# A change to a kernel

A Trainium2 kernel in raw Bass. Each change is traced through the code before it is run; then its result is given, and at the end why.

## The inputs

From the reference program:

~~~python
D_MODEL = 1024
BATCH = 1
SEQ = 512
DEPTH = 1
N_Q_HEADS = 16
N_KV_HEADS = 4
HEAD_DIM = 64
WINDOW = 128
ATTN_BLOCK = WINDOW
SSD_EXPAND = 2
D_INNER = SSD_EXPAND * D_MODEL
SSD_HEAD_DIM = 64
N_SSD_HEADS = D_INNER // SSD_HEAD_DIM
N_SSD_GROUPS = 4
D_STATE = 128
SSD_CONV = 4
CHUNK = 128
D_FF = 2816
FFN_CONV = 3
EPS = 1e-5
NEG = -1e30
Q_DIM = N_Q_HEADS * HEAD_DIM
KV_DIM = N_KV_HEADS * HEAD_DIM
BC_DIM = N_SSD_GROUPS * D_STATE
XBC_DIM = D_INNER + 2 * BC_DIM
IN_SPLITS = (Q_DIM, KV_DIM, KV_DIM, D_INNER, XBC_DIM, N_SSD_HEADS, D_MODEL, D_MODEL)
IN_DIM = sum(IN_SPLITS)
kernel_name = "hybrid_swa_sink_ssd_convffn"
_drawn_inputs = setup_inputs
def setup_inputs(seed: int = 0) -> dict:
    key = jax.random.key(seed)
    ks = jax.random.split(key, 24)
    f32 = jnp.float32
    nrm = lambda k, shape, scale: jax.random.normal(k, shape, f32) * scale
    dt0 = jnp.exp(jax.random.uniform(ks[9], (DEPTH, N_SSD_HEADS), f32,
                                     jnp.log(0.001), jnp.log(0.1)))
    return {
        "x": nrm(ks[0], (BATCH, SEQ, D_MODEL), 1.0),
        "norm1_w": 1.0 + nrm(ks[1], (DEPTH, D_MODEL), 0.02),
        "w_in": nrm(ks[2], (DEPTH, D_MODEL, IN_DIM), D_MODEL ** -0.5),
        "b_gate": nrm(ks[3], (DEPTH, 2 * D_MODEL), 0.02),
        "attn_sinks": nrm(ks[4], (DEPTH, N_Q_HEADS), 0.5),
        "w_attn_o": nrm(ks[5], (DEPTH, Q_DIM, D_MODEL), Q_DIM ** -0.5),
        "ssd_conv_w": nrm(ks[6], (DEPTH, SSD_CONV, XBC_DIM), SSD_CONV ** -0.5),
        "ssd_conv_b": nrm(ks[7], (DEPTH, XBC_DIM), 0.02),
        "dt_bias": dt0 + jnp.log(-jnp.expm1(-dt0)),
        "a_log": jnp.log(jax.random.uniform(ks[10], (DEPTH, N_SSD_HEADS), f32, 1.0, 16.0)),
        "d_skip": 1.0 + nrm(ks[11], (DEPTH, N_SSD_HEADS), 0.02),
        "ssd_norm_w": 1.0 + nrm(ks[12], (DEPTH, D_INNER), 0.02),
        "w_ssd_o": nrm(ks[13], (DEPTH, D_INNER, D_MODEL), D_INNER ** -0.5),
        "w_out": nrm(ks[14], (DEPTH, D_MODEL, D_MODEL), D_MODEL ** -0.5),
        "norm2_w": 1.0 + nrm(ks[15], (DEPTH, D_MODEL), 0.02),
        "w_up": nrm(ks[16], (DEPTH, D_MODEL, 2 * D_FF), D_MODEL ** -0.5),
        "ffn_conv_w": nrm(ks[17], (DEPTH, FFN_CONV, 2 * D_FF), FFN_CONV ** -0.5),
        "ffn_conv_b": nrm(ks[18], (DEPTH, 2 * D_FF), 0.02),
        "w_down": nrm(ks[19], (DEPTH, D_FF, D_MODEL), D_FF ** -0.5),
        "final_norm_w": 1.0 + nrm(ks[20], (D_MODEL,), 0.02),
    }
def setup_inputs(seed=0):
    import zlib
    import numpy as np
    out = dict(_drawn_inputs(seed))
    spreads = {}
    factors = {'norm1_w': 3.161,
     'b_gate': 8.0,
     'attn_sinks': 28.496,
     'ssd_conv_b': 3.838,
     'd_skip': 62.704,
     'ssd_norm_w': 5.556,
     'norm2_w': 4.27,
     'ffn_conv_b': 4.311,
     'final_norm_w': 8.709}
    for name, (base, spread) in spreads.items():
        noise = np.random.default_rng([zlib.crc32(name.encode()), seed]).standard_normal(out[name].shape)
        drawn = base * np.exp(spread * noise) if base else spread * noise
        out[name] = __import__('jax').numpy.asarray(drawn.astype(out[name].dtype))
    for name, factor in factors.items():
        out[name] = (out[name] * factor).astype(out[name].dtype)
    return out
~~~

## The kernel

This version passes the check below. Parts that the changes do not touch are left out, as marked.

~~~python
import concourse.bass as bass
from concourse import mybir
from contextlib import ExitStack
F32 = mybir.dt.float32
F32R = mybir.dt.float32r
I32 = mybir.dt.int32
ALU = mybir.AluOpType
ACT = mybir.ActivationFunctionType
AX = mybir.AxisListType
P = 128
SEQ, D = 512, 1024
NT = SEQ // P
KT = D // P
HQ, HKV, HD = 16, 4, 64
GQ = HQ // HKV
DI = 2 * D
NH, NG, NS = 32, 4, 128
HG = NH // NG
TG = DI // NG // P
XBC = DI + 2 * NG * NS
FF = 2816
FT = FF // P
EPS = 1e-5
NEG = -1e30
Q0 = 0
K0 = Q0 + HQ * HD
V0 = K0 + HKV * HD
Z0 = V0 + HKV * HD
X0 = Z0 + DI
B0 = X0 + DI
# ... lines 31 to 33 left out
CH = 2048
VW = HKV * HD + NH
CHUNKS = [("vd", 0), ("vd", 1), ("k", 0)] + [("q", i) for i in range(4)]
# ... lines 37 to 43 left out
SO_BANK = (0, 2, 4, 0)
# ... lines 45 to 47 left out
AT = {ch: n for n, ch in enumerate(CHUNKS)}
UP0 = AT[("up", 0)]
UP_LOOP = (1, FT // 2 - 1)
def is_loop(kind, i):
    return kind == "up" and UP_LOOP[0] <= i // 2 < UP_LOOP[1]
def opens_loop(kind, i):
    return kind == "up" and i == 2 * UP_LOOP[0]
FORM_B = ("vd", "out", "down")
DONE = {}
_n = 0
for _c, (_kind, _i) in enumerate(CHUNKS):
    for _p in range(4 if _kind in FORM_B else 2):
        _n += 1
        DONE[_c, _p] = _n
# ... lines 62 to 66 left out
N_ATT = NT * HKV
N_SSD = NG * NT
SLOTS = {"PE": 2, "ACT": 3, "DVE": 3, "POOL": 1}
ATT_STAGES = (
# ... lines 71 to 74 left out
SSD_STAGES = (
# ... lines 76 to 80 left out
RIDES = {}
def ride(engine, slot, what, n):
    RIDES.setdefault((engine, slot), []).append((n, what))
def first_unit(n):
    if n < N_SSD // 2:
        return 2 * AT[("ga", 0)] + 2.125 * n
    return 2 * AT[("xs", 6)] - 1 + 1.875 * (n - N_SSD // 2)
# ... lines 88 to 93 left out
for _g in range(NG):
    _n = _g * NT + NT - 1
    _u = int(first_unit(_n)) + 4
    _last = _g == NG - 1
    _u += 0 if _last else 1
    ride("PE", 2 * _u - 1, "sum_features", _n)
    ride("PE", 2 * _u + (3 if _last else 5), "spread_rms", _n)
    for _k in range(TG + 2):
        _at = _u + (min(_k, 1) if _last else _k + (_k > 0))
        ride("ACT", 3 * _at + 2, "group_norm", (_g, _k))
        ride("DVE", 3 * _at + (4 if not _last and _k == 0 else 2), "group_norm", (_g, _k))
_u = 2 * AT[("q", 1)] + 1
ride("PE", 2 * _u + 1, "cumulated_decay", -2)
# ... lines 107 to 111 left out
def rides_at(engine, c, u, slot=0):
    return sorted(RIDES.get((engine, SLOTS[engine] * (2 * c + u) + slot), []),
                  key=lambda r: r[0] if isinstance(r[0], int) else r[0][0] * NT + NT - 1.5)
def att_step(n):
    return 2 * (n // 8) + n % 2, (n % 8) // 2
def hybrid_layer(nc, x, norm1_w, w_in, b_gate, attn_sinks, w_attn_o, ssd_conv_w, ssd_conv_b, dt_bias,
# ... lines 118 to 120 left out
    with ctx:
        base = 16512
        def sb(name, shape, kb, dt=F32):
            return nc.alloc_sbuf_tensor_at(name, shape, dt, offset=base + int(kb * 1024))
# ... lines 125 to 133 left out
        bc = sb("bc", [P, 2 * NG, SEQ], 144)
        qT = sb("qT", [P, 8, SEQ], 160)
        a_hi = sb("a_hi", [P, 8, SEQ], 160, F32R)
        a_lo = sb("a_lo", [P, 8, SEQ], 96, F32R)
        kT = sb("kT", [P, 2, SEQ], 176)
        v = sb("v", [P, NT, HKV * HD], 180)
        cacc = sb("conv_acc", [P, 2, SEQ], 184)
        cth = sb("conv_tanh", [P, 2, SEQ], 188)
# ... lines 142 to 149 left out
        S = sb("scores", [P, 2, GQ, P], 128)
        Pr = sb("probs", [P, 2, GQ, P], 132)
        pt = sb("probs_t", [P, GQ, P], 136)
        ptc = sb("probs_t_cur", [P, 2, GQ, P], 138)
        ptp_of = [sb(f"probs_t_prev{i}", [P, GQ, P], o) for i, o in enumerate((142, 203.5))]
        ag_of = [sb(f"decay{i}", [P, 3, HG, P], o) for i, o in enumerate((128, 160))]
        xc_of = [sb(f"xdt{i}", [P, SEQ], o) for i, o in enumerate((140, 172))]
# ... lines 157 to 195 left out
        PS = ctx.enter_context(nc.psum_tensor("banks", [P, 8, 512], F32))
        NX = XBC // P
        PARAM_SIZES = (5 * NX, 4 * FT + 32, 4 * FT)
        CW = lambda k, t: cwh[:, k * NX + t:k * NX + t + 1]
        CB = lambda t: cwh[:, 4 * NX + t:4 * NX + t + 1]
        bg0 = 4 * FT
        snw = pcol[:, 1, bg0 + 16:bg0 + 32]
        def FW(k, j, f):
            if j:
                return fwh[:, k, bass.ds(f, 1)]
            return pcol[:, 1 + k // 2, bass.ds((k % 2) * 2 * FT + f, 1)]
# ... lines 207 to 217 left out
        acs_d = nc.dram_tensor("acs_scratch", [NH, SEQ], F32, kind="Internal").ap()
        mixa_d = nc.dram_tensor("mixa_scratch", [KT, P, SEQ], F32, kind="Internal").ap()
        gs_d = nc.dram_tensor("gs_scratch", [KT, P, SEQ], F32, kind="Internal").ap()
        PARAM_ROWS = [
# ... lines 222 to 233 left out
        def sem(name):
            return ctx.enter_context(nc.semaphore(name))
# ... lines 236 to 255 left out
        a_sc, a_cur, a_sel, a_max, a_m, a_nm, a_exp, a_es, a_den, a_rd, a_pr = [sem("att_" + s) for s in (
            "scores", "cur", "selected", "max", "m", "negm", "exp", "sink", "den", "rden", "probs")]
        a_df = sem("att_sinkdiff")
        a_tp, a_pt, a_ptc, a_ptp, a_pv, a_oh, a_ol = [sem("att_" + s) for s in (
# ... lines 260 to 278 left out
        def down_tiles(i):
            sizes = (3, 3, 4, 4, 4, 4)
            kc = i % 6
            return sum(sizes[:kc]), sizes[kc]
        def chunk_dmas(c):
            kind, i = CHUNKS[c]
            slot = raw[:, c % 2, :]
            def cols(w, k0, nk, c0, nc_):
                return w[k0 * P:(k0 + nk) * P, c0:c0 + nc_].rearrange("(t p) n -> p t n", p=P)
            a = slot.rearrange("p (t n) -> p t n", t=KT)
            b = slot.rearrange("p (t n) -> p t n", t=4)
            if kind == "k":
                return [(a, cols(win, 0, KT, K0, 256))]
            if kind == "q":
                res = []
                for u in range(2):
                    t = 2 * i + u
                    G, j = t // GQ, t % GQ
                    for hh in range(2):
                        c0 = Q0 + ((2 * G + hh) * GQ + j) * HD
                        res.append((a[:, :, u * P + hh * HD:u * P + (hh + 1) * HD], cols(win, 0, KT, c0, HD)))
                return res
            if kind == "vd":
                s = slot[:, 0:4 * VW].rearrange("p (t n) -> p t n", t=4)
                return [(s[:, :, 0:HKV * HD], cols(win, 4 * i, 4, V0, HKV * HD)),
                        (s[:, :, HKV * HD:VW], cols(win, 4 * i, 4, DT0, NH))]
            c0 = {"bc": B0, "xs": X0, "z": Z0, "ga": GA0, "gs": GS0}.get(kind)
            if c0 is not None:
                return [(a, cols(win, 0, KT, c0 + 256 * i, 256))]
            if kind == "ao":
                res = []
                for G in range(2):
                    for hh in range(2):
                        r0 = (2 * G + hh) * GQ * HD
                        src = w_attn_o[0][r0:r0 + GQ * HD, 256 * i:256 * i + 256].rearrange("(j d) n -> d j n", d=HD)
                        res.append((a[hh * HD:(hh + 1) * HD, G * GQ:(G + 1) * GQ, :], src))
                return res
            if kind == "so":
# ... lines 317 to 325 left out
        def tiles_in(c):
            kind, i = CHUNKS[c]
            if kind == "vd":
                return 4, VW
            if kind == "down":
                return down_tiles(i)[1], 512
            return (4, 512) if kind == "out" else (KT, 256)
        def halves(c):
            n, w = tiles_in(c)
            return (0, (n // 2) * w), ((n // 2) * w, n * w)
# ... lines 336 to 341 left out
        def first_pair(it):
            return isinstance(it, int) and it == 0
        def tile_of(buf, f):
            return buf[:, f, :] if isinstance(f, int) else buf[:, bass.ds(f, 1), :].rearrange("p one l -> p (one l)")
        block = ctx.enter_context(nc.Block())
        @block.sync
        def _(eng):
            def load_up(it, j):
                c = UP0 + j
                slot = raw[:, c % 2, :].rearrange("p (t n) -> p t n", t=KT)
                eng.wait_ge(w_split, 4 * it + 2 * (c - 1))
                src = w_up[0][:, bass.ds(256 * it + j * FF, 256)].rearrange("(t p) n -> p t n", p=P)
                eng.dma_start(slot, src).then_inc(w_in_slot[c % 2], 16)
            for c in range(len(CHUNKS)):
# ... lines 356 to 359 left out
                if is_loop(*CHUNKS[c]):
                    continue
                for t in ((0, 1), (2, 3))[c] if c < 2 else ():
                    eng.dma_start(xnat[:, t, :], x[0, t * P:(t + 1) * P, :]).then_inc(x_in[t], 16)
                    if t == 0:
# ... lines 365 to 381 left out
            for t in range(NT):
                for nh in range(2) if t == NT - 1 else (slice(0, 2),):
                    eng.wait_ge(f_out, 2 * t + (1 if nh == 0 else 2))
                    cols = slice(0, D) if t < NT - 1 else slice(nh * 512, nh * 512 + 512)
                    eng.dma_start(out[0, t * P:(t + 1) * P, cols], fo[:, t, cols]).then_inc(f_st, 16)
            eng.wait_ge(f_st, 16 * (NT + 1))
        @block.gpsimd
        def _(eng):
            n = [0]
            def made(ins):
                n[0] += 1
                ins.then_inc(consts, 1)
# ... lines 394 to 413 left out
            for c, (kind, i) in enumerate(CHUNKS):
                if kind == "so" and i[1] == 1:
                    if i[0] == 0:
                        eng.wait_ge(c_out, 24)
                    for j in range(2):
                        f = 2 * i[0] + j
                        if i[0] == 0:
                            eng.wait_ge(ao_sp[j], 16 * 4)
                            eng.wait_ge(gs_sp[j], 16 * 4)
                        else:
                            eng.wait_ge(so_lo, 2 * (i[0] - 1) + j + 1)
                        eng.dma_start(cacc[:, j, :], mixa_d[f]).then_inc(so_in[j], 16)
                        eng.dma_start(cth[:, j, :], gs_d[f]).then_inc(so_in[j], 16)
                for u in range(2):
# ... lines 428 to 433 left out
                    for n, what in rides_at("POOL", c, u):
                        if what == "probs_t_prev":
# ... lines 436 to 438 left out
                            eng.tensor_tensor(ptp_of[n % 2][:, :, :], pt[:, :, :],
                                              mprevT[:, :].unsqueeze(1).broadcast_to([P, GQ, P]),
                                              ALU.mult).then_inc(a_ptp, 1)
                        elif what == "mask_cb":
# ... lines 443 to 463 left out
        def _(eng):
            A = nc.scalar
            def split(c, pairs=0):
                eng.wait_ge(w_in_slot[c % 2], 16 * pairs + loads_before[c])
                if c >= 2:
                    eng.wait_ge(gemm_done, 4 * pairs + DONE[c - 2])
                for lo_, hi_ in halves(c):
                    A.activation(whi[:, c % 2, lo_:hi_], raw[:, c % 2, lo_:hi_], ACT.Copy).then_inc(w_rounded, 1)
            def norm_square(t, k, src, scratch, total, root):
                if k:
                    eng.wait_ge(n_sq, k)
                A.activation(scratch, src[:, t, :], ACT.Square, accum_out=total[:, t:t + 1]).then_inc(n_sq, 1)
                eng.wait_ge(n_sq, k + 1)
                A.activation(root[:, t:t + 1], total[:, t:t + 1], ACT.Sqrt, bias=epsc, scale=1.0 / D).then_inc(n_sd, 1)
            def norm_round(t, k, hi):
                for hf in range(2):
                    eng.wait_ge(n_tp, 2 * k + hf + 1)
                    A.activation(hi[:, hf * KT // 2:(hf + 1) * KT // 2, t * P:(t + 1) * P],
                                 PS[:, 4 + 2 * (t % 2) + hf, :].rearrange("p (k l) -> p k l", l=P),
                                 ACT.Copy).then_inc(n_hi, 1)
            def rides(c, u, slot):
                for n, what in rides_at("ACT", c, u, slot):
# ... lines 486 to 492 left out
                    elif what == "own_scores":
                        eng.wait_ge(a_sc, n + 1)
                        if n >= 2:
                            eng.wait_ge(a_exp, GQ * (n - 1))
                        sv = PS[:, 2 + 2 * (n % 2):4 + 2 * (n % 2), :].rearrange("p b (j s) -> p (b j) s", j=2)
                        A.activation(S[:, n % 2, :, :], sv[:, :, P:2 * P], ACT.Copy).then_inc(a_cur, 1)
                    elif what == "exponentials":
                        eng.wait_ge(a_nm, n + 1)
                        if n >= 2:
                            eng.wait_ge(a_tp, n - 1)
                        for j in range(GQ):
                            A.activation(Pr[:, n % 2, j, :], S[:, n % 2, j, :], ACT.Exp, bias=nm[:, n % 2, j:j + 1],
                                         accum_out=rsum[:, n % 2, j:j + 1]).then_inc(a_exp, 1)
                        eng.wait_ge(a_df, n + 1)
                        A.activation(es[:, n % 2, :], es[:, n % 2, :], ACT.Exp).then_inc(a_es, 1)
                    elif what == "probs_t_out":
                        eng.wait_ge(a_tp, n + 1)
                        if n:
                            eng.wait_ge(a_ptc, n)
                            eng.wait_ge(a_ptp, n)
                        A.activation(pt[:, :, :], PS[:, 6, :].rearrange("p (j q) -> p j q", j=GQ),
                                     ACT.Copy).then_inc(a_pt, 1)
                    elif what == "attended_hi":
# ... lines 516 to 518 left out
                        eng.wait_ge(a_pv, n // 2 + 1)
                        A.activation(a_hi[:, (g // 2) * GQ:(g // 2) * GQ + GQ, b * P:(b + 1) * P],
                                     PS[:, 7, :].rearrange("p (j q) -> p j q", j=GQ),
                                     ACT.Copy).then_inc(a_oh, 1)
                    elif what == "load_decay":
# ... lines 524 to 534 left out
                    elif what in ("clamp_0", "clamp_1"):
                        a_ = ag_of[n // 8][:, n % 3, :, :]
                        late = int(what == "clamp_1")
                        if late == 0:
                            eng.wait_ge(d_ab[n % 3], 16 * (n // 3 + 1))
                        for hd in range(4 * late, 4 * late + 4):
                            col = (n % NT) * NH + HG * (n // NT) + hd
                            ins = A.activation(a_[:, hd, :], a_[:, hd, :], ACT.Relu, bias=acs[:, col:col + 1],
# ... lines 543 to 548 left out
                    elif what == "load_start_decay":
                        g, cc = n // NT, n % NT
                        if n:
                            eng.wait_ge(d_y, n)
                        for hh in range(2):
                            src = acs_d[HG * g:HG * g + HG, cc * P:(cc + 1) * P].rearrange("(i two) l -> two i l", two=2)[hh]
                            eng.dma_start(e2[hh * HD:(hh + 1) * HD, :, :],
                                          src.unsqueeze(0).broadcast_to([HD, TG, P])).then_inc(d_e2, 16)
                    elif what == "bc_out":
                        eng.wait_ge(d_bc, n + 1)
# ... lines 559 to 581 left out
            def up_unit(it, j, u):
# ... lines 583 to 585 left out
                if not first_pair(it):
                    eng.wait_ge(u_lo if j else u_mul, 2 * it + (u - 1))
                A.activation(dst, PS[:, b, :], ACT.Identity, bias=FW(3, j, 2 * it + u),
                             scale=FW(2, j, 2 * it + u)).then_inc(u_acc, 1)
# ... lines 590 to 606 left out
            for c, (kind, i) in enumerate(CHUNKS):
# ... lines 608 to 617 left out
                for u in range(2):
                    rides(c, u, 0)
                    if kind in ("k", "q"):
                        eng.wait_ge(gemm_done, DONE[c, u])
                        if kind == "k":
                            A.activation(kT[:, u, :], PS[:, u, :], ACT.Copy).then_inc(qk_ready, 1)
                        else:
                            A.activation(qT[:, 2 * i + u, :], PS[:, u, :], ACT.Copy,
                                         scale=HD ** -0.5).then_inc(qk_ready, 1)
                    elif kind in ("bc", "xs"):
                        t = 2 * i + u + (16 if kind == "bc" else 0)
                        eng.wait_ge(gemm_done, DONE[c, u])
                        if k_conv == 0:
# ... lines 631 to 702 left out
        def _(eng):
            V = nc.vector
            def bcast(cols, n, width):
                return cols.unsqueeze(2).broadcast_to([P, n, width])
            def split(c, pairs=0):
                if c == 2:
                    eng.wait_ge(w_split, 4)
                for k, (lo_, hi_) in enumerate(halves(c)):
                    eng.wait_ge(w_rounded, 4 * pairs + (2 * c + k + 1))
                    V.tensor_tensor(wlo[:, c % 2, lo_:hi_], raw[:, c % 2, lo_:hi_], f32(whi[:, c % 2, lo_:hi_]),
                                    ALU.subtract).then_inc(w_split, 1)
            def norm_scale(t, k, src, root, inv, dst, row):
                eng.wait_ge(n_sd, k + 1)
                V.reciprocal(inv[:, t:t + 1], root[:, t:t + 1]).then_inc(n_rs, 1)
                eng.wait_ge(n_rs, k + 1)
                if t == 0:
                    eng.wait_ge(n2_in if k else n1_in, 16)
                if k >= 2:
                    eng.wait_ge(n_tp, 2 * (k - 1))
                V.scalar_tensor_tensor(out=dst[:, t % 2, :], in0=src[:, t, :], scalar=inv[:, t:t + 1], in1=row[:, :],
                                       op0=ALU.mult, op1=ALU.mult).then_inc(n_sc, 1)
            def norm_lo(t, k, hi, lo):
                for hf in range(2):
                    eng.wait_ge(n_hi, 2 * k + hf + 1)
                    part = (slice(0, P), slice(hf * KT // 2, (hf + 1) * KT // 2), slice(t * P, (t + 1) * P))
                    V.tensor_tensor(lo[part], PS[:, 4 + 2 * (t % 2) + hf, :].rearrange("p (k l) -> p k l", l=P),
                                    f32(hi[part]), ALU.subtract).then_inc(n_lo, 1)
            def final_tile(t):
                if t == 0:
                    eng.wait_ge(fnw_in, 16)
                eng.wait_ge(f_sd, t + 1)
                V.reciprocal(frs[:, t:t + 1], fsd[:, t:t + 1]).then_inc(f_rs, 1)
                eng.wait_ge(f_rs, t + 1)
                for nh in range(2):
                    half_ = slice(nh * 512, nh * 512 + 512)
                    V.scalar_tensor_tensor(out=fo[:, t, half_], in0=h[:, t, half_], scalar=frs[:, t:t + 1],
                                           in1=fnw[:, half_], op0=ALU.mult, op1=ALU.mult).then_inc(f_out, 1)
            n_yo = n_yx = n_stm = 0
            def rides(c, u, slot):
                nonlocal n_yo, n_yx, n_stm
                for n, what in rides_at("DVE", c, u, slot):
                    if what == "group_norm":
                        gg, part = n
                        f = TG * gg + part - 1
                        if part == 0:
# ... lines 748 to 750 left out
                            V.reciprocal(grs, gsd).then_inc(g_rs, 1)
                        else:
                            if part <= TG:
                                eng.wait_ge(g_bc, gg + 1)
# ... lines 755 to 776 left out
                    elif what == "mask_and_max":
                        g, b_ = att_step(n)
                        k = n % 2
                        snk_ = snk[:, GQ * g:GQ * g + GQ]
                        eng.wait_ge(a_cur, n + 1)
                        if b_:
                            prev = PS[:, 2 + 2 * k:4 + 2 * k, :].rearrange("p b (j s) -> p (b j) s", j=2)[:, :, 0:P]
                        else:
                            prev = negt[:, :].unsqueeze(1).broadcast_to([P, GQ, P])
                        V.copy_predicated(S[:, k, :, :], mprev[:, :].unsqueeze(1).broadcast_to([P, GQ, P]),
                                          prev).then_inc(a_sel, 1)
                        eng.wait_ge(a_sel, n + 1)
                        V.tensor_reduce(mx[:, k, :], S[:, k, :, :], AX.X, ALU.max).then_inc(a_max, 1)
                        eng.wait_ge(a_max, n + 1)
                        V.tensor_tensor(m_[:, k, :], mx[:, k, :], snk_, ALU.max).then_inc(a_m, 1)
                        eng.wait_ge(a_m, n + 1)
                        V.tensor_scalar(nm[:, k, :], m_[:, k, :], -1.0, None, ALU.mult).then_inc(a_nm, 1)
                        V.tensor_tensor(es[:, k, :], snk_, m_[:, k, :], ALU.subtract).then_inc(a_df, 1)
                    elif what == "probabilities":
                        k = n % 2
                        eng.wait_ge(a_exp, GQ * (n + 1))
                        eng.wait_ge(a_es, n + 1)
                        V.tensor_tensor(den[:, k, :], rsum[:, k, :], es[:, k, :], ALU.add).then_inc(a_den, 1)
                        eng.wait_ge(a_den, n + 1)
                        V.reciprocal(rden[:, k, :], den[:, k, :]).then_inc(a_rd, 1)
                        eng.wait_ge(a_rd, n + 1)
                        V.tensor_tensor(Pr[:, k, :, :], Pr[:, k, :, :], bcast(rden[:, k, :], GQ, P),
                                        ALU.mult).then_inc(a_pr, 1)
                    elif what == "probs_t_own":
                        eng.wait_ge(a_pt, n + 1)
                        if n >= 2:
                            eng.wait_ge(a_pv, n // 2)
                        V.tensor_tensor(ptc[:, n % 2, :, :], pt[:, :, :], tri[:, :].unsqueeze(1).broadcast_to([P, GQ, P]),
                                        ALU.mult).then_inc(a_ptc, 1)
                    elif what == "attended_lo":
                        if n % 2 == 0:
                            continue
                        g, b_ = att_step(n)
                        tl = slice((g // 2) * GQ, (g // 2) * GQ + GQ)
                        tok = slice(b_ * P, (b_ + 1) * P)
                        eng.wait_ge(a_oh, n // 2 + 1)
                        V.tensor_tensor(a_lo[:, tl, tok], PS[:, 7, :].rearrange("p (j q) -> p j q", j=GQ),
                                        f32(a_hi[:, tl, tok]), ALU.subtract).then_inc(a_ol, 1)
                    elif what == "x_dt":
# ... lines 821 to 824 left out
                        V.tensor_tensor(xc[:, :].rearrange("p (h q) -> p h q", h=HG), xv,
                                        bcast(dt[:, cc, hs], HG, HD), ALU.mult).then_inc(d_xc, 1)
                        if n == 0:
                            eng.wait_ge(d_ddt, 1)
                        V.tensor_tensor(xcd[:, :].rearrange("p (h q) -> p h q", h=HG), xv,
                                        bcast(ddt[:, cc, hs], HG, HD), ALU.mult).then_inc(d_xcd, 1)
                    elif what == "decayed_cb":
                        eng.wait_ge(d_cbm, n + 1)
                        eng.wait_ge(d_exp, n + 1)
                        V.tensor_tensor(ag, ag, bncb[:, P:2 * P].unsqueeze(1).broadcast_to([P, HG, P]), ALU.mult).then_inc(d_m, 1)
                    elif what == "new_state":
# ... lines 836 to 839 left out
                        elif cc < NT - 1:
                            if n == 1:
                                eng.wait_ge(d_cd, 1)
                            V.tensor_tensor(sv, sv, bcast(cdec[:, cc, hs], HG, HD), ALU.mult).then_inc(d_stm, 1)
                            n_stm += 1
                            eng.wait_ge(d_stm, n_stm)
                            V.tensor_tensor(st[:, :], st[:, :], PS[:, 6, :], ALU.add).then_inc(d_stp, 1)
                    elif what == "gated_y":
# ... lines 848 to 854 left out
                        if cc:
# ... lines 856 to 863 left out
                            V.tensor_tensor(yv, yv, dg, ALU.add).then_inc(d_yd, 1)
                        else:
                            eng.wait_ge(d_e2x, n + 1)
                            V.tensor_tensor(yv, xsv, dg, ALU.add).then_inc(d_yd, 1)
# ... lines 868 to 894 left out
            for c, (kind, i) in enumerate(CHUNKS):
# ... lines 896 to 905 left out
                if kind == "vd" and i == 1:
                    for t in range(NT):
                        eng.wait_ge(gemm_done, DONE[c, t])
                        V.tensor_copy(v[:, t, :], PS[:, t, 0:HKV * HD]).then_inc(v_ready, 1)
                        if t == 0:
                            eng.wait_ge(params_in, 16 * len(PARAM_ROWS))
                        V.tensor_tensor(dtr[:, t, :], PS[:, t, HKV * HD:VW], dtb[:, :],
                                        ALU.add).then_inc(v_ready, 1)
                    eng.wait_ge(pcols_t, 3)
# ... lines 915 to 919 left out
                    for k in range(4):
                        o = (k % 2) * 2 * FT + FT
                        V.tensor_scalar(fwh[:, k, :], pcol[:, 1 + k // 2, o:o + FT], 0.5, None, ALU.mult).then_inc(pcols, 1)
                    for hh in range(2):
                        V.tensor_copy(dsk[hh * HD:(hh + 1) * HD, :], dskb[hh * HD:(hh + 1) * HD, hh:NH:2]).then_inc(pcols, 1)
                    X = dtr[:, :, :].rearrange("p t h -> p (t h)")
                    e, z, w, pl, r, q_ = (s_[:, :] for s_ in sp)
                    eng.wait_ge(v_ready, 2 * NT)
                    V.tensor_scalar(q_, X, -1.0, None, ALU.mult).then_inc(spd, 1)
                    eng.wait_ge(spd, 1)
                    V.tensor_tensor(e, X, q_, ALU.max).then_inc(spc, 1)
                    eng.wait_ge(spa, 2)
                    def chained(ins):
                        nonlocal n_sp
                        n_sp += 1
                        ins.then_inc(spd, 1)
                        eng.wait_ge(spd, n_sp + 1)
# ... lines 937 to 944 left out
                    chained(V.scalar_tensor_tensor(out=pl, in0=z, scalar=2.0, in1=pl, op0=ALU.mult, op1=ALU.mult))
                    chained(V.tensor_scalar(r, X, 0.0, None, ALU.max))
                    chained(V.tensor_tensor(dt[:, :, :].rearrange("p t h -> p (t h)"), r, pl, ALU.add))
                    V.scalar_tensor_tensor(out=q_.rearrange("p (t h) -> p t h", t=NT), in0=dt[:, :, :], scalar=-1.0,
                                           in1=nA[:, :].unsqueeze(1).broadcast_to([P, NT, NH]),
                                           op0=ALU.mult, op1=ALU.mult).then_inc(da_ready, 1)
                if kind == "down" and i == 9:
                    eng.wait_ge(f_sq, NT)
                    V.tensor_scalar(fhb, fhs, 1.0 / D, EPS, ALU.mult, ALU.add).then_inc(f_bias, 1)
                if kind in FORM_B and kind != "vd":
                    add, nh, last = (h_add, i // 2, i % 2 == 1) if kind == "out" else (dn_add, i // 6, i % 6 == 5)
                    if last:
                        for t in range(NT):
                            eng.wait_ge(gemm_done, DONE[c, t])
                            if kind == "out" and nh == 0 and t == 0:
                                eng.wait_ge(h_in, 16)
                            hv = h[:, t, nh * 512:nh * 512 + 512]
                            V.tensor_tensor(hv, hv, PS[:, (4, 0)[nh] + t, :], ALU.add).then_inc(add, 1)
                            if kind == "out" and nh == 1:
                                if t == NT - 1:
                                    norm_scale(t, NT + t, h, hsd, hrs, hsc, n2row)
                                    split(c + 2)
                                if t:
                                    norm_lo(t - 1, NT + t - 1, hn_hi, hn_lo)
                                if t < NT - 1:
                                    norm_scale(t, NT + t, h, hsd, hrs, hsc, n2row)
                                if t == NT - 2:
                                    split(c + 1)
                            if kind == "down" and nh == 1 and t:
                                final_tile(t - 1)
                        if kind == "out" and nh == 1:
                            norm_lo(NT - 1, 2 * NT - 1, hn_hi, hn_lo)
                    continue
                for u in range(2):
                    rides(c, u, 0)
                    if kind not in ("bc", "xs"):
                        rides(c, u, 1)
                    b = PS[:, u, :]
                    if kind in ("bc", "xs"):
                        t = 2 * i + u + (16 if kind == "bc" else 0)
                        acc = cacc[:, u, :]
                        eng.wait_ge(c_acc, k_conv + 1)
                        for back in (1, 2, 3):
                            if back > 1:
                                eng.wait_ge(c_tap, 3 * k_conv + back - 1)
                            V.scalar_tensor_tensor(out=acc[:, back:SEQ], in0=b[:, 0:SEQ - back], scalar=CW(3 - back, t),
                                                   in1=acc[:, back:SEQ], op0=ALU.mult, op1=ALU.add).then_inc(c_tap, 1)
                        rides(c, u, 1)
                        eng.wait_ge(c_tanh, k_conv + 1)
                        dst = bc[:, t - 16, :] if kind == "bc" else xs[:, t, :]
                        V.scalar_tensor_tensor(out=dst, in0=cth[:, u, :], scalar=1.0, in1=acc,
                                               op0=ALU.add, op1=ALU.mult).then_inc(c_out, 1)
                        k_conv += 1
                    elif kind == "z":
                        eng.wait_ge(z_tanh, k_z + 1)
                        if k_z == 0:
                            eng.wait_ge(acs_out, 16)
                        V.scalar_tensor_tensor(out=sz[:, 2 * i + u, :], in0=cth[:, u, :], scalar=1.0, in1=b,
                                               op0=ALU.add, op1=ALU.mult).then_inc(z_out, 1)
                        k_z += 1
                    elif kind == "ao":
                        eng.wait_ge(gemm_done, DONE[c, u])
                        eng.wait_ge(g_tanh, 2 * i + u + 1)
                        if i:
                            eng.wait_ge(ao_sp[u], 16 * i)
                        V.scalar_tensor_tensor(out=cacc[:, u, :], in0=cth[:, u, :], scalar=1.0, in1=b,
                                               op0=ALU.add, op1=ALU.mult).then_inc(ao_out, 1)
                    elif kind == "so" and i[1] == 1:
                        f = 2 * i[0] + u
                        eng.wait_ge(gemm_done, DONE[c, u])
                        eng.wait_ge(so_in[u], 32 * (i[0] + 1))
                        V.scalar_tensor_tensor(out=cth[:, u, :], in0=cth[:, u, :], scalar=1.0,
                                               in1=PS[:, SO_BANK[i[0]] + u, :], op0=ALU.add, op1=ALU.mult).then_inc(so_g, 1)
                        eng.wait_ge(so_g, f + 1)
                        V.tensor_tensor(cacc[:, u, :], cacc[:, u, :], cth[:, u, :], ALU.add).then_inc(so_a, 1)
                        eng.wait_ge(so_hi, f + 1)
                        V.scalar_tensor_tensor(out=mix_lo[:, f, :], in0=cacc[:, u, :], scalar=0.5, in1=f32(mix_hi[:, f, :]),
                                               op0=ALU.mult, op1=ALU.subtract).then_inc(so_lo, 1)
                    elif kind == "up":
                        up_unit(i // 2, i % 2, u)
                    rides(c, u, 2)
            final_tile(NT - 1)
        @block.tensor
        def _(eng):
            T = nc.tensor
            freed_by = {}
            def take(b, sem_, value):
                if b in freed_by:
                    eng.wait_ge(*freed_by[b])
                freed_by[b] = (sem_, value)
            def three(out_, w, m, first, last):
                T.matmul(out_, w[0], m[0], start=first, stop=False)
                T.matmul(out_, w[0], m[1], start=False, stop=False)
                return T.matmul(out_, w[1], m[0], start=False, stop=last)
            def norm_transposes(t, k, src):
                b = 4 + 2 * (t % 2)
                if k == 0:
                    eng.wait_ge(consts, 11)
                eng.wait_ge(n_sc, k + 1)
                for hf in range(2):
                    take(b + hf, n_lo, 2 * k + hf + 1)
                    for j in range(4):
                        kt = 4 * hf + j
                        ins = T.transpose(PS[:, b + hf, j * P:(j + 1) * P], src[:, t % 2, kt * P:(kt + 1) * P], ident[:, :])
                    ins.then_inc(n_tp, 1)
            def rides(c, u, slot):
                for n, what in rides_at("PE", c, u, slot):
                    g, cc = n // NT, n % NT
                    tok = slice(cc * P, (cc + 1) * P)
                    if what == "cumulated_decay" and n == -2:
                        eng.wait_ge(da_ready, 1)
                        take(2, acs_ev, 1)
                        for t in range(NT):
                            ins = T.matmul(PS[0:NH, 2, t * P:(t + 1) * P], sp[5][:, t * NH:(t + 1) * NH], tri[:, :],
                                           start=True, stop=True)
                        ins.then_inc(acs_mm, 1)
                    if what == "cumulated_decay" and n == -1:
                        eng.wait_ge(acs_ev, 1)
                        take(3, acs_nat, 3)
                        for t in range(NT):
                            T.transpose(PS[:, 3, t * NH:(t + 1) * NH], acsT[:, t * P:(t + 1) * P],
                                        ident[0:NH, 0:NH])
                        T.matmul(PS[:, 3, NT * NH:2 * NT * NH], ones[:, :], sp[5][:, :], start=True,
                                 stop=True).then_inc(acs_tp, 1)
                    if what == "scores" and n % 2 == 0:
                        g, b_ = att_step(n)
                        if n % 8 == 0:
                            eng.wait_ge(qk_ready, 6 + n // 2)
                        for hh in range(2):
                            for q_ in range(2):
                                take(2 + 2 * hh + q_, a_sel, n + hh + 1)
                        k0_ = max(b_ - 1, 0) * P
                        for j in range(GQ):
                            c0 = (j % 2) * 2 * P + (0 if b_ else P)
                            for hh in range(2):
                                rows = slice(hh * HD, (hh + 1) * HD)
                                ins = T.matmul(PS[:, 2 + 2 * hh + j // 2, c0:(j % 2 + 1) * 2 * P],
                                               qT[rows, (g // 2) * GQ + j, b_ * P:(b_ + 1) * P],
                                               kT[rows, g // 2, k0_:(b_ + 1) * P], start=True, stop=True)
                                if j == GQ - 1:
                                    ins.then_inc(a_sc, 1)
                    if what == "probs_t":
                        eng.wait_ge(a_pr, n + 1)
                        take(6, a_pt, n + 1)
                        for j in range(GQ):
                            ins = T.transpose(PS[:, 6, j * P:(j + 1) * P], Pr[:, n % 2, j, :], ident[:, :])
                        ins.then_inc(a_tp, 1)
                    if what == "values" and n % 2:
                        g, b_ = att_step(n - 1)
                        eng.wait_ge(a_ptc, n + 1)
                        eng.wait_ge(a_ptp, n + 1)
                        take(7, a_ol, n // 2 + 1)
                        for back in (1, 0) if b_ else (0,):
                            for hh in range(2):
                                rows = slice(hh * HD, (hh + 1) * HD)
                                probs = ptp_of[hh][:, :, :] if back else ptc[:, hh, :, :]
                                ins = T.matmul(PS[rows, 7, :], v[:, b_ - back, (g + hh) * HD:(g + hh + 1) * HD],
                                               probs.rearrange("p j q -> p (j q)"), start=back == 1 or b_ == 0,
                                               stop=back == 0)
                        ins.then_inc(a_pv, 1)
                    if what == "x_and_bc":
                        eng.wait_ge(c_out, 8 + 4 * (g + 1))
                        take(2, d_xcd, n + 1)
                        for t in range(TG):
                            ins = T.transpose(PS[:, 2, t * P:(t + 1) * P], xs[:, TG * g + t, tok], ident[:, :])
                        ins.then_inc(d_x, 1)
                        take(3, d_bcs, n + 1)
                        T.transpose(PS[:, 3, 0:P], bc[:, g, tok], ident[:, :])
                        T.matmul(PS[:, 3, P:2 * P], bc[:, g, tok], bc[:, NG + g, tok], start=True,
                                 stop=True).then_inc(d_bc, 1)
                    if what == "products":
                        ag, xc, xcd = ag_of[n // 8], xc_of[n // 8], xcd_of[n // 8]
                        if cc < NT - 1:
                            eng.wait_ge(d_xcd, n + 1)
                            eng.wait_ge(d_bcs, n + 1)
                            take(6, d_stp, (NT - 1) * g + cc + 1)
                            T.matmul(PS[:, 6, :], bncb[:, 0:P], xcd[:, :], start=True, stop=True)
                        if cc:
                            eng.wait_ge(d_stp, (NT - 1) * g + cc)
                            take(4, d_yd, n + 1)
                            for t in range(TG):
                                T.matmul(PS[:, 4, t * P:(t + 1) * P], st[:, t * P:(t + 1) * P],
                                         bc[:, NG + g, tok], start=True, stop=True)
                        eng.wait_ge(d_m, n + 1)
                        eng.wait_ge(d_xc, n + 1)
                        take(5, d_yd, n + 1)
                        for hd in range(HG):
                            o = (hd % 2) * HD
                            ins = T.matmul(PS[o:o + HD, 5, (hd // 2) * P:(hd // 2 + 1) * P],
                                           xc[:, hd * HD:(hd + 1) * HD], ag[:, n % 3, hd, :],
                                           start=True, stop=True)
                        ins.then_inc(d_mm, 1)
                    if what == "sum_features":
                        eng.wait_ge(d_s2, n + 1)
                        take(7, g_sd, g + 1)
                        for c_ in range(NT):
                            ins = T.matmul(PS[:, 7, c_:c_ + 1], sq2[:, c_, :], ones[:, 0:1],
                                           start=True, stop=True)
                        ins.then_inc(d_sum, 1)
                    if what == "spread_rms":
                        eng.wait_ge(g_rs, g + 1)
                        take(7, g_w, TG * (g + 1))
                        for c_ in range(NT):
                            ins = T.transpose(PS[:, 7, c_ * P:(c_ + 1) * P],
                                              grs[:, c_:c_ + 1].broadcast_to([P, P]), ident[:, :])
                        ins.then_inc(g_bc, 1)
            def unit(c, u, b, k0, mh, ml, first, last, tok):
                kind = CHUNKS[c][0]
                for kt in range(KT):
                    if kt == KT // 2:
                        rides(c, u, 0)
                    if u == 0 and tok.start == 0 and kt in (0, KT // 2):
                        eng.wait_ge(w_split, 2 * c + 1 + (kt > 0))
                    if kind == "so" and (k0 + kt) % TG == 0:
                        eng.wait_ge(g_lo, k0 + kt + TG)
                    w_ = slice(kt * 256 + u * P, kt * 256 + (u + 1) * P)
                    ins = three(PS[:, b, tok], (whi[:, c % 2, w_], wlo[:, c % 2, w_]),
                                (mh[:, k0 + kt, tok], ml[:, k0 + kt, tok]), first and kt == 0, last and kt == KT - 1)
                return ins
            def up_unit(it, j, u):
                c = UP0 + j
                eng.wait_ge(u_tap, 8 * it + 2 * (2 * j + u) - 6)
                for kt in range(KT):
                    if u == 0 and kt in (0, KT // 2):
                        eng.wait_ge(w_split, 4 * it + 2 * c + 1 + (kt > 0))
                    w_ = slice(kt * 256 + u * P, kt * 256 + (u + 1) * P)
                    ins = three(PS[:, 2 * j + u, :], (whi[:, c % 2, w_], wlo[:, c % 2, w_]),
                                (hn_hi[:, kt, :], hn_lo[:, kt, :]), kt == 0, kt == KT - 1)
                ins.then_inc(gemm_done, 1)
            norm_transposes(0, 0, xsc)
            norm_transposes(1, 1, xsc)
            k_conv = k_z = 0
            for c, (kind, i) in enumerate(CHUNKS):
                half = tiles_in(c)[0] // 2
                if (kind, i) == ("out", 2):
                    continue
                if opens_loop(kind, i):
                    with eng.Fori(*UP_LOOP) as it:
                        for j in range(2):
                            for u in range(2):
                                up_unit(it, j, u)
                if is_loop(kind, i):
                    continue
                if kind in FORM_B:
                    if kind == "vd":
                        nk, width, k0, first, last = 4, VW, 4 * i, i == 0, i == 1
                        mh, ml, b0 = xn_hi, xn_lo, 0
                        took, per = v_ready, 2
                    elif kind == "out":
                        nk, width, k0, first, last = 4, 512, 4 * (i % 2), i != 1, i % 2 == 1
                        mh, ml, b0 = mix_hi, mix_lo, (4, 0)[i // 2]
                        took, per = h_add, 1
                        if i < 2:
                            eng.wait_ge(so_lo, k0 + 4)
                    else:
                        k0, nk = down_tiles(i)
                        width, first, last = 512, i % 6 == 0, i % 6 == 5
                        mh, ml, b0 = act_hi, act_lo, (4, 0)[i // 6]
                        took, per = dn_add, 1
                        eng.wait_ge(u_lo, k0 + nk)
                    nth = {"vd": 0, "out": i // 2, "down": i // 6}[kind]
                    cs = (c - 1, c) if (kind, i) == ("out", 3) else (c,)
                    for t in range(NT):
                        if kind == "vd" and first:
                            if 0 < t < NT - 1:
                                norm_transposes(t + 1, t + 1, xsc)
                            eng.wait_ge(n_lo, 2 * t + 2)
                        if first:
                            take(b0 + t, took, per * (NT * nth + t + 1))
# ... lines 1214 to 1232 left out
                for u in range(2):
                    b, k0, first, last = u, 0, True, True
                    mh, ml = xn_hi, xn_lo
                    if kind == "k":
# ... lines 1237 to 1267 left out
                    if kind == "up" and i < 2:
                        if i == 0 and u == 0:
                            for cu in range(4):
# ... lines 1271 to 1274 left out
                                if cu >= 1:
                                    take(cu, u_tap, 2 * cu + 2)
                                ins = unit(c + cu // 2, cu % 2, cu, 0, mh, ml, True, True, slice(0, SEQ // 2))
                            eng.wait_ge(n_lo, 4 * NT)
                        unit(c, u, b, 0, mh, ml, True, True, slice(SEQ // 2, SEQ)).then_inc(gemm_done, 1)
                        continue
                    unit(c, u, b, k0, mh, ml, first, last, slice(0, SEQ)).then_inc(gemm_done, 1)
                    rides(c, u, 1)
_INS = ["x", "norm1_w", "w_in", "b_gate", "attn_sinks", "w_attn_o", "ssd_conv_w", "ssd_conv_b", "dt_bias",
        "a_log", "d_skip", "ssd_norm_w", "w_ssd_o", "w_out", "norm2_w", "w_up", "ffn_conv_w", "ffn_conv_b",
        "w_down", "final_norm_w"]
def kernel(**inputs):
# ... lines 1287 to 1292 left out
    for name in _INS:
        a = _np.ascontiguousarray(inputs[name])
        arrays[f"in_{name}"] = a
        args.append(nc.dram_tensor(f"in_{name}", a.shape, _mybir.dt.from_np(a.dtype), kind="ExternalInput").ap())
    out = nc.dram_tensor("out_0", (1, SEQ, D), F32, kind="ExternalOutput").ap()
# ... lines 1298 to 1301 left out
~~~

## The check

Each version is built for the chip and then run in the instruction-level simulator with its race detector on. The run must end, and the outputs must be finite and agree with the reference within bounds. A version can fail by a data race, a semaphore race, a deadlock, NaN or inf, wrong values, a read of memory that it has not written, or a refusal by the build. The simulator fills memory that was never written with NaN and refuses most reads of bytes that still belong to an earlier tile.

## Change 1, to the kernel above

~~~diff
--- before.py
+++ after.py
@@ -1078,9 +1078,17 @@
                             c0 = (j % 2) * 2 * P + (0 if b_ else P)
                             for hh in range(2):
                                 rows = slice(hh * HD, (hh + 1) * HD)
-                                ins = T.matmul(PS[:, 2 + 2 * hh + j // 2, c0:(j % 2 + 1) * 2 * P],
-                                               qT[rows, (g // 2) * GQ + j, b_ * P:(b_ + 1) * P],
-                                               kT[rows, g // 2, k0_:(b_ + 1) * P], start=True, stop=True)
+                                if n < 4:
+                                    ins = T.matmul(PS[:, 2 + 2 * hh + j // 2, c0:(j % 2 + 1) * 2 * P],
+                                                   qT[rows, (g // 2) * GQ + j, b_ * P:(b_ + 1) * P],
+                                                   kT[rows, g // 2, k0_:(b_ + 1) * P], start=True, stop=True)
+                                for late in range(2) if n >= 4 else ():
+                                    q0_, k2_ = b_ * P + late * HD, max((b_ - 1) * P + late * HD, 0)
+                                    c1 = (j % 2) * 2 * P + P + (late + 1) * HD
+                                    ins = T.matmul(PS[late * HD:(late + 1) * HD, 2 + 2 * hh + j // 2,
+                                                      c1 - (q0_ + HD - k2_):c1],
+                                                   qT[rows, (g // 2) * GQ + j, q0_:q0_ + HD],
+                                                   kT[rows, g // 2, k2_:q0_ + HD], start=True, stop=True)
                                 if j == GQ - 1:
                                     ins.then_inc(a_sc, 1)
                     if what == "probs_t":
~~~

### Trace

1. The diff has one hunk, in the PE ride "scores". For `n < 4` the old matmul stays. For `n >= 4` each (j, hh) matmul becomes two, `late` 0 and 1, each with 64 queries on output partitions `late*64` to `late*64+63`. It touches banks 2 to 5, `qT`, `kT`, new indices `q0_`, `k2_`, `c1`, and the placement of `then_inc(a_sc, 1)`. Takes and waits are textually unchanged.

2. Trips. The branch runs for even n only, and `att_step` gives b_=0 at n=0, b_=1 at n=2, b_=2 at n=4, b_=3 at n=6, b_=0 at n=8 (g=2), b_=3 at n=14. Each trip serves units n and n+1, as hh 0 in banks 2, 3 and hh 1 in banks 4, 5.

3. Column and key arithmetic at n=4, b_=2, j=0.
   - late 0: q0_=256, k2_=128, c1=192, width 320-128=192, so columns 0:192 hold keys 128:320. Key 128 at column 0 matches the old layout with k0_=128.
   - late 1: q0_=320, k2_=192, c1=256, width 192, so columns 64:256 hold keys 192:384. Key 192 belongs at column 64, and it is there.
   - j=1 adds 256 to the columns and ends at 512, within one 2 KiB bank.
   - n=14, b_=3, late 1: q0_=448, k2_=320, keys 320:512, inside SEQ.

4. The clamp at n=8, b_=0.
   - late 0: q0_=0, k2_=max(-128,0)=0, width 64, c1=192, columns 128:192 with keys 0:64.
   - late 1: q0_=64, k2_=max(-64,0)=0, width 128, c1=256, columns 128:256 with keys 0:128.
   - The old form put keys 0:128 at columns 128:256, so every key keeps its column. Operand and output widths agree in both halves.

5. Which scores are no longer computed? For b_>0, rows 0:64 lose own keys 64:127 (columns 192:256), and rows 64:128 lose previous keys 0:63 (columns 0:64). For b_=0 only the first group is lost. Does a consumer use them? ACT copies all of `sv[:, :, P:2 * P]` to `S`, so rows 0:64 of S at s=64..127 get old bank contents. DVE then runs `copy_predicated(S, mprev, prev)`. The construction of `mprev` is not shown, but with WINDOW = 128 and tiles of 128, query q needs own keys s<=q and previous keys s>q (distance q+128-s below 128). So the mask must be s>q. On rows 0:64, s>=64 is always above q and the copied old value is replaced. On rows 64:128, previous s<=63 is never above q and is not selected. Edges: q=63 uses own 0..63 and previous 64..127, both in columns 0:192; q=64 uses own 0..64 and previous 65..127, all within 64:256.

6. For b_=0 the replacement comes from `negt`, with the same mask, so rows 0:64 at s>=64 receive the negative fill. That `max` and `exp` run only after the predicated copy follows from `eng.wait_ge(a_sel, n + 1)`. No arithmetic touches a stale score, so a stale value cannot leak through a product.

7. Are the old bytes ever unwritten? The reads still cover them. At n=2 the retained full form with b_=1 has c0=0 for j even and 256 for j odd, so j=0..3 with hh=0,1 write all 128 partitions and all 512 columns of banks 2, 3, 4, 5. This precedes n=4 in PE order. Later users of banks 2 and 3, such as "cumulated_decay", only overwrite part of them with finite numbers. `start=True` clears bits and not data, as the Trainium skill's PSUM page states, so unwritten columns stay readable. No NaN source appears.

8. Can the stale bytes race? Their last writers are PE matmuls. ACT waits `a_sc >= n + 1`, and the Trainium skill's TensorE page gives matmuls start and completion in program order, so an increment on a later matmul covers earlier ones. The next writer waits through `take(2 + 2 * hh + q_, a_sel, n + hh + 1)` from the previous trip. The predicated copy that raises `a_sel` follows `a_cur`, raised by the ACT copy, so both readers are finished. That wait stands before all new matmuls.

9. Semaphore count. `if j == GQ - 1` stands outside the `late` loop and inside hh, so `ins` is the late 1 matmul. a_sc rises once per hh, two per trip, reaching 16 after n=14, as before. The late 0 write of that pair is issued earlier on PE and is covered by step 8. No wait can starve. For n<4, `range(2) if n >= 4 else ()` adds nothing and does not replace `ins`.

10. Operand legality. Stationary is `qT[rows, ..., 64 columns]`, moving is `kT[rows, ...]` with 64, 128 or 192 columns, both F32 and both starting at partition 0 or 64. Output starts at partition 0 or 64 with 64 partitions, which are column positions the skill allows, and "values" already writes `PS[rows, 7, :]` in such halves. Row and column tiling compose into 64 by 64 tiles.

11. Could two row tiles meet in one bank? hh 0 uses row tile 0 with banks 2, 3, and hh 1 uses row tile 64 with banks 4, 5. The two `late` halves share a row tile and differ only in column tile, on disjoint partitions of one bank, which is allowed. j=0 and j=1 in one bank share the row tile too. Each product is a single `start=True, stop=True` matmul, so cleared bits break no open accumulation.

12. Query and key readiness. `qk_ready` is still waited at n=0 and n=8, and the new slices are subsets of the old ones, so no new bytes of `qT` or `kT` are read.

13. Weighing. The riskiest access is ACT's read of columns 192:256 on rows 0:64, now stale from n=4 on. It is written by the full n=2 form and discarded by `copy_predicated` under s>q. The remaining doubt is the unseen line building `mprev`, whose meaning is fixed by the window. No fault is found, and the forecast is a pass.

Verdict before the run: it passes the check (chance of passing: 92 in 100).

### Result

The version passed the check.

## Why change 1 passed

A near version read memory that it had not written, or went out of bounds:

~~~text
RuntimeError: Attempt to read data for psum tensor banks (id: 1) accessed memory that's partially uninitialized
~~~

From that version to this one:

~~~diff
--- before.py
+++ after.py
@@ -1074,14 +1074,20 @@
                             for q_ in range(2):
                                 take(2 + 2 * hh + q_, a_sel, n + hh + 1)
-                        H = P // 2
+                        k0_ = max(b_ - 1, 0) * P
                         for j in range(GQ):
+                            c0 = (j % 2) * 2 * P + (0 if b_ else P)
                             for hh in range(2):
                                 rows = slice(hh * HD, (hh + 1) * HD)
-                                for late in range(2):
-                                    k0_, k1_ = max((b_ - 1) * P + late * H, 0), b_ * P + H + late * H
-                                    c1 = (j % 2) * 2 * P + P + H + late * H
-                                    ins = T.matmul(PS[late * H:(late + 1) * H, 2 + 2 * hh + j // 2, c1 - (k1_ - k0_):c1],
-                                                   qT[rows, (g // 2) * GQ + j, b_ * P + late * H:b_ * P + (late + 1) * H],
-                                                   kT[rows, g // 2, k0_:k1_], start=True, stop=True)
+                                if n < 4:
+                                    ins = T.matmul(PS[:, 2 + 2 * hh + j // 2, c0:(j % 2 + 1) * 2 * P],
+                                                   qT[rows, (g // 2) * GQ + j, b_ * P:(b_ + 1) * P],
+                                                   kT[rows, g // 2, k0_:(b_ + 1) * P], start=True, stop=True)
+                                for late in range(2) if n >= 4 else ():
+                                    q0_, k2_ = b_ * P + late * HD, max((b_ - 1) * P + late * HD, 0)
+                                    c1 = (j % 2) * 2 * P + P + (late + 1) * HD
+                                    ins = T.matmul(PS[late * HD:(late + 1) * HD, 2 + 2 * hh + j // 2,
+                                                      c1 - (q0_ + HD - k2_):c1],
+                                                   qT[rows, (g // 2) * GQ + j, q0_:q0_ + HD],
+                                                   kT[rows, g // 2, k2_:q0_ + HD], start=True, stop=True)
                                 if j == GQ - 1:
                                     ins.then_inc(a_sc, 1)
~~~

The fragile place is ACT's `sv[:, :, P:2 * P]`, which copies all 128 rows of the own-key columns. From n=4 the new matmuls leave rows 0:64 without columns 192:256 and 448:512. For b_ > 0 they also leave rows 64:128 without columns 0:64 and 256:320, which `copy_predicated` reads as `prev`.

The line that keeps this right is `if n < 4:`. At n=0, where b_ is 0 and c0 is 128 or 384, the full products write columns 128:256 and 384:512 on all rows, which are all the columns that ACT's first read takes. At n=2 `att_step` gives b_=1, so c0 is 0 or 256. The full products then write all 512 columns of banks 2 to 5 on all rows. Later stale scores are finite, and the predicated copy replaces or skips them.

The near version ran `for late in range(2)` from n=0. There late 0 has `k0_` 0 and `k1_` 64, so it writes only columns 128:192 or 384:448. The message, "partially uninitialized" in `banks`, fits ACT's first read. It does not name the pair. Likely it is rows 0:64, columns 448:512 of bank 2 or 3: "vd" had written only columns 0:288 there, and "cumulated_decay" only rows 0:32 of bank 2. `norm_transposes` had already filled banks 4 and 5.

The deciding rule, from the check and the message, is that every PSUM byte read must have been written, even if a mask discards it.

On a chip. No chip run of this version is shown, and a pass in the simulator leaves that open.

The trace in hindsight. The forecast was right, and step 7 decided it with the full write at n=2. One wording in step 7 is false: "Later users of banks 2 and 3, such as "cumulated_decay"". Its n=-2 ride sits at the end of "q" chunk 1. "scores" n=0 waits `qk_ready` 6, which needs that chunk's second unit, and the ride list sorts -2 first. That user comes earlier, and the conclusion stands.
The other counts hold on recount: widths 192, 64 and 128, `a_sc` 16 after n=14, and one row tile per bank.
Step 5 inferred `mprev` from the window because its construction is left out. The pass settles that doubt for the simulator. The order of the remaining rides on banks 2 and 3 also lies in left-out lines.

To carry over. When matmuls are narrowed to skip masked scores while the readers keep the full width, check that an earlier full-width write covers every skipped PSUM byte, per row range and bank, before the first read. Then check that the select discards the stale values.
